# A change to a kernel

A Trainium2 kernel in raw Bass. Each change is traced through the code before it is run; then its result is given, and at the end why.

## The inputs

From the reference program:

~~~python
D_MODEL = 1024
BATCH = 1
SEQ = 512
DEPTH = 1
N_MIXERS = 2
D_RNN = 1280
LRU_BLOCKS = 16
LRU_BLOCK_W = D_RNN // LRU_BLOCKS
CONV_W = 4
LRU_C = 8.0
N_HEADS = 16
N_KV_HEADS = 4
HEAD_DIM = 64
GROUP = N_HEADS // N_KV_HEADS
WINDOW = 128
ATT_BLOCK = WINDOW
Q_DIM = N_HEADS * HEAD_DIM
KV_DIM = N_KV_HEADS * HEAD_DIM
QKV_DIM = Q_DIM + 2 * KV_DIM
N_GROUPS = 4
EXPERTS_PER_GROUP = 8
N_EXPERTS = N_GROUPS * EXPERTS_PER_GROUP
TOP_K = 2
D_EXPERT = 512
MOE_BLOCK = 128
ALPHA = (2 * DEPTH) ** 0.25
BETA = (8 * DEPTH) ** -0.25
LN_EPS = 1e-5
N_REC_LAYERS = (DEPTH + N_MIXERS - 1) // N_MIXERS
N_ATT_LAYERS = DEPTH // N_MIXERS
DEPTH_2 = 2
FOURIER_WIDTH = 512
FOURIER_GROUP = FOURIER_WIDTH // N_GROUPS
CONV_WIDTH = 512
CONV_K = 3
POOL_WIDTH = 512
POOL_GROUP = POOL_WIDTH // N_GROUPS
POOL_WINDOWS = (2, 4, 8, 16)
OUT_GROUP = D_MODEL // N_GROUPS
N_BRANCHES = 3
D_FF = 2816
EPS = 1e-6
OFF_F = 0
OFF_B = OFF_F + FOURIER_WIDTH
OFF_C = OFF_B + CONV_WIDTH
def setup_inputs(seed=0):
    out = dict(first_inputs(seed))
    for name, value in second_inputs(seed + 1).items():
        if name != "x":
            out[name + "_2"] = value
    return out
def setup_inputs(seed=0):
    import zlib
    import numpy as np
    out = dict(_drawn_inputs(seed))
    spreads = {}
    factors = {'rec_b_r': 25.311,
     'rec_b_i': 22.874,
     'moe_b_group': 5.355,
     'moe_b_expert': 4.321,
     'g_ffn1_2': 4.136,
     'pool_scale_2': 22.042,
     'g_ffn2_2': 34.131,
     'g_final_2': 22.911,
     'g_mix_2': 3.591}
    for name, (base, spread) in spreads.items():
        noise = np.random.default_rng([zlib.crc32(name.encode()), seed]).standard_normal(out[name].shape)
        drawn = base * np.exp(spread * noise) if base else spread * noise
        out[name] = __import__('jax').numpy.asarray(drawn.astype(out[name].dtype))
    for name, factor in factors.items():
        out[name] = (out[name] * factor).astype(out[name].dtype)
    return out
~~~

## The kernel

This version passes the check below. Parts that the changes do not touch are left out, as marked.

~~~python
from contextlib import ExitStack
import concourse.bass as bass
from concourse import mybir
F32 = mybir.dt.float32
F32R = mybir.dt.float32r
BF16 = mybir.dt.bfloat16
U32 = mybir.dt.uint32
ALU = mybir.AluOpType
ACT = mybir.ActivationFunctionType
AX_X = mybir.AxisListType.X
P = 128
T = 512
D = 1024
TT = T // P
DT = D // P
# ... lines 16 to 26 left out
FFT = FF // P
LAYERS = 2
# ... lines 29 to 31 left out
W = 1024
# ... lines 33 to 42 left out
PARAM_GROUPS = [("conv_w", CONV_W * RT), ("conv_b", RT), ("b_r", RT), ("b_i", RT), ("lam", RT),
                ("g_ffn1", LAYERS * DT), ("g_mix", LAYERS * DT), ("g_ffn2", LAYERS * DT),
                ("pool_scale", LAYERS * DT), ("g_final", DT), ("w_conv", LAYERS * 3 * 4),
# ... lines 46 to 66 left out
NRAW, NMORE, NLATE, NSPLIT = 5, 9, 1, 4
# ... lines 68 to 72 left out
UP = FFT // 2
CHUNKS = UP // 2
# ... lines 75 to 77 left out
def weight_table(io):
    loads, load_at, blocks, at = [], {}, [], {}
    def fetch(key, *parts):
        load_at[key] = len(loads)
        loads.append(parts)
    def block(key):
        at[key] = len(blocks)
        blocks.append(key)
    def put(key, *parts):
        fetch(key, *parts)
        block(key)
    for j in range(2 * RT):
        put(("in", j), (0, io["rec_in"][j], W))
    for k in range(RT):
        put(("out", k), (0, io["rec_out"][k], W))
    for n in range(NPAIR + 1):
        for h in range(2):
            if n < NPAIR:
                for name in ("moe1", "moe3"):
                    for q in range(4):
                        put((name, 2 * n + h, q), (0, io[name][2 * n + h, q], W))
            if n >= 1:
                for q in range(FET):
                    put(("moe2", 2 * n - 2 + h, q), (0, io["moe2"][2 * n - 2 + h, q], W))
    for l in range(LAYERS):
# ... lines 103 to 110 stand in the diff
                if 2 <= j < 2 * CHUNKS:
                    for q in range(2 * (j % 2), 2 * (j % 2) + 2):
                        c = j // 2 - 1
                        put(("w2", i, c, q), (0, io[f"w2_{name}"][l, 4 * c + q], W))
            for c, q in ((CHUNKS - 1, 0), (CHUNKS - 1, 1), (CHUNKS, 0), (CHUNKS - 1, 2), (CHUNKS - 1, 3), (CHUNKS, 1)):
                put(("w2", i, c, q), (0, io[f"w2_{name}"][l, 4 * c + q], W))
            if name == "a":
                def column(c):
                    put(("win", l, c), (0, io["w_in"][l, c], W))
                def dft(n):
                    col, kts = DFT_CHUNKS[n]
                    width = sum(w for _, w, _ in kts)
                    put(("dft_s", l, n), (0, io["dft_s"][:, col:col + width], width))
                for c in range(4):
                    column(IN_F + c)
                for what in ("c0", "dft_c", "c1", "p0", "c2", "dft_s", "p1", "c3", "p2", "p3"):
                    if what == "dft_c":
                        put(("dft_c", l), (0, io["dft_c"], 2 * P))
                    elif what == "dft_s":
                        dft(0)
                        dft(1)
                    elif what[0] == "c":
# ... lines 133 to 136 left out
                for j in range(DT):
                    put(("small", l, j), (0, io["mix_small"][l, j], 6 * P))
                    for kind in range(3):
                        column(IN_G + kind * DT + j)
                for j in TILES:
                    put(("w_o", l, j), (0, io["w_o"][l, j], W))
    return loads, load_at, blocks, at
def slot_table(loads):
    owner, total, slot, landed, before = {}, [0] * NRAW + [16] * 4 + [0] * (NMORE + NLATE - 4), [], [], []
    for c, parts in enumerate(loads):
# ... lines 147 to 149 left out
        elif c >= N_REC:
# ... lines 151 to 155 left out
        slot.append(i)
        landed.append(total[i])
    return slot, landed, before
# ... lines 159 to 162 left out
def bank_table():
# ... lines 164 to 175 left out
    for o in range(1, 8):
        use(("out", o), "sum", o + 1)
# ... lines 178 to 185 left out
    for n in range(NPAIR + 1):
        for h in range(2):
            if n < NPAIR:
                use(("up", n, h, 0), "sil", 2 * n + h + 1)
                use(("up", n, h, 1), "hd", 2 * n + h + 1)
# ... lines 191 to 200 left out
    for l in range(LAYERS):
        for i in (2 * l, 2 * l + 1):
            for j in range(UP):
                n = UP * i + j
# ... lines 205 to 217 left out
            if i % 2 == 0:
# ... lines 219 to 222 left out
                for what in ("c0", "dft_c", "c1", "p0", "c2", "dft_s", "p1", "c3", "p2", "p3"):
# ... lines 224 to 226 left out
                    elif what == "dft_s":
                        for g in range(4):
                            use(("tm", l, g), "tmc", 4 * l + g + 1)
                    elif what[0] == "c":
# ... lines 231 to 242 left out
                    use(("wo", l, pos), "res", 88 * l + 40 + pos + 1)
    use(("stat", 6), "rs1", 7, 7)
    place, last = {}, {}
    for key, b, name, count in uses:
        place[key] = (b, last.get(b))
        last[b] = (name, count)
    return place
SIGNALS = """acc ahi alo av b_act b_clear b_dve b_pe b_rows b_store b_weight bd c11 c12 c21 c22 cg cleared cm cntok cv cvr
cvv dnm ehi elo fin fin_a fin_g fin_p fo fta ftd fu ga gat gex ghi gl glo gm gr gs hd hh hhi hi hlo htn idx ix
lgc lgm lo lo_pool mm mvp out par pp pr pu pz res ri rkm rout router rows rs1 rs2 rs3 rt1 rtc sc1 sd sg sil sl
smm snap spa spp spr sq sqr srec stm stt sum tbm th tmc tmf tmm tsm turn un used uu vv wsum wt x1d x1g x1t xgf
xgh xgl xhi xhi2 xin xlo xlo0 xn xn2 xnv xr xtn yea yev yhi ylo yy zf zp zz""".split()
def build(nc, io):
    with ExitStack() as ctx:
        def sb(name, shape, dt=F32, into=None):
            return (into or ctx).enter_context(nc.sbuf_tensor(name, shape, dt))
        s = {name: ctx.enter_context(nc.semaphore("s_" + name)) for name in SIGNALS}
        s_raw = [ctx.enter_context(nc.semaphore(f"s_raw{i}")) for i in range(NRAW + NMORE + NLATE)]
# ... lines 261 to 266 stand in the diff
        w_hi = sb("w_hi", [P, NSPLIT, W], F32R)
        w_lo = sb("w_lo", [P, NSPLIT, W], F32R)
        params = sb("params", [P, NPAR])
        consts = sb("consts", [P, NCONST])
        ones = sb("ones", [P, P])
        with ExitStack() as first:
            x_tok = sb("x_tok", [P, TT, D], into=first)
            with ExitStack() as rec:
                xc = sb("xc", [P, RT, T], into=rec)
                bd = sb("bd", [P, 2 * len(BD_PAIRS), P], into=rec)
                x_hi = sb("x_hi", [P, RT, T], F32R, rec)
                x_lo = sb("x_lo", [P, RT, T], F32R, rec)
                gate = sb("gate", [P, 2, T], into=rec)
                hs = sb("hs", [P, RT, T], into=rec)
                xrp = sb("xrp", [P, 2, T + CONV_W - 1], into=rec)
                rg = sb("rg", [P, 2, T], into=rec)
                ig = sb("ig", [P, 2, T], into=rec)
# ... lines 284 to 287 left out
            with ExitStack() as moe:
                raw_more = sb("raw_more", [P, NMORE, W], into=moe)
                gb = sb("gb", [P, 2, D], into=moe)
# ... lines 291 to 313 left out
                with ExitStack():
                    with ExitStack() as router:
                        x1T = sb("x1T", [P, DT, T], into=router)
                    with ExitStack() as branch_only:
                        o_raw = sb("o_raw", [P, W], into=branch_only)
                        o_hi = sb("o_hi", [P, W], F32R, branch_only)
                        o_lo = sb("o_lo", [P, W], F32R, branch_only)
                        xe = sb("xe", [P, 3, D], into=branch_only)
                        ye = sb("ye", [P, 3, D], into=branch_only)
                        xeT_hi = sb("xeT_hi", [P, 2, D], F32R, branch_only)
                        xeT_lo = sb("xeT_lo", [P, 2, D], F32R, branch_only)
                with ExitStack() as combine:
                    ysl = sb("ysl", [P, 2 * TT, D], into=combine)
        g_hi = sb("g_hi", [P, 8, T], F32R)
        g_lo = sb("g_lo", [P, 8, T], F32R)
        raw_late = sb("raw_late", [P, NLATE, W])
        xT = sb("xT", [P, DT, T])
        rsq = sb("rsq", [P, T])
        with ExitStack() as ffn:
            xf_hi = sb("xf_hi", [P, KH, 7 * HALF], F32R, ffn)
            xf_lo = sb("xf_lo", [P, KH, 7 * HALF], F32R, ffn)
            sums = sb("sums", [P, 2, W], into=ffn)
# ... lines 336 to 365 left out
        x1_dram = nc.dram_tensor("x1_rows", (T, D), F32, kind="Internal").ap()
        ys_dram = nc.dram_tensor("y_rows", (2 * T, D), F32, kind="Internal").ap()
# ... lines 368 to 373 left out
        loads, load_at, blocks, at = weight_table(io)
        slot, landed, before = slot_table(loads)
        bank_place = bank_table()
        NCH = len(blocks)
        C_DENSE = N_REC + 12 * NE
        in_used = [0]
        for key in blocks:
            in_used.append(in_used[-1] + (key[0] not in ("AB", "S", "D")))
        block_of = {load_at[key]: c for c, key in enumerate(blocks) if key in load_at}
# ... lines 383 to 386 left out
        def raw_of(k):
            i = slot[k]
# ... lines 389 to 393 left out
        def up_raw(i, j, m, h):
            return raw_of(load_at["up", i, j, m, h])
        def source_of(c):
            key = blocks[c]
            if key[0] == "S":
                return sums[:, key[3], :]
            if key[0] in ("AB", "D"):
                return up_raw(*key[1:], int(key[0] == "D"))
            return raw_of(load_at[key])
        def split_of(c):
            n = W if blocks[c] not in load_at else load_width(load_at[blocks[c]])
            return w_hi[:, c % NSPLIT, 0:n], w_lo[:, c % NSPLIT, 0:n]
        def released(c):
            key = blocks[c]
            if key[0] in ("AB", "S", "D"):
                return s["pr"], 14 * (UP * key[1] + key[2]) + {"AB": 3, "S": 7, "D": 13}[key[0]] + key[3]
            return s["used"], in_used[c + 1]
        def on_pool(c):
            return c < N_REC and c % 3 == 2
        def lo_signal(c):
            n = sum(on_pool(k) for k in range(min(c + 1, N_REC)))
            return (s["lo_pool"], n) if on_pool(c) else (s["lo"], c + 1 - n)
        def raw_free(k):
            if k in block_of:
                return lo_signal(block_of[k])
            _, i, j, m, h = next(key for key in load_at if load_at[key] == k)
            return lo_signal(at["D", i, j, m]) if h else (s["elo"], 2 * (UP * i + j) + 1 + m)
# ... lines 421 to 428 left out
        GLO_FF = [2 * UP * i + 24 * ((i + 1) // 2) for i in range(2 * LAYERS)]
        MIX_ORDER = [("u", 0), ("u", 1), ("u", 2), ("u", 3), ("c", 0), ("c", 1), ("p", 0), ("c", 2), ("f", 0), ("f", 1),
                     ("f", 2), ("f", 3), ("p", 1), ("c", 3), ("p", 2), ("p", 3)] + [("m", j) for j in range(DT)]
        GLO_MIX = [{key: 2 * UP * (2 * l + 1) + 24 * l + n + 1 for n, key in enumerate(MIX_ORDER)} for l in range(LAYERS)]
# ... lines 433 to 435 left out
        for l in range(LAYERS):
# ... lines 437 to 440 left out
        XGF0 = [sum(24 if FORMS[q] else 8 for q in range(p)) for p in range(7)]
        XGL0 = [sum(16 if FORMS[q] else 8 for q in range(p)) for p in range(7)]
        XF = [(0, 1), (1, 3), (3, 5), (5, 7)]
        def ff_pass(i):
            return 3 * (i // 2) + 2 * (i % 2)
        def down_done(i, n):
            c, pos = n // 8, n % 8
            q, second = pos // 2, pos % 2
            if c < CHUNKS - 1:
                return released(at["w2", i, c, q]) if second else (s["wt"], 22 * i + 4 * c + q + 1)
            if second and q % 2:
                return released(at["w2", i, CHUNKS, q // 2])
            return s["wt"], 22 * i + 4 * (CHUNKS - 1) + (1, 2, 3, None, 4, 5, 6)[pos]
        def sync_program(e):
            def load(k):
                if before[k] is not None:
                    e.wait_ge(*raw_free(before[k]))
                elif slot[k] == NRAW + NMORE:
                    e.wait_ge(s["used"], C_DENSE)
                elif slot[k] == NRAW:
                    e.wait_ge(s["ri"], 2 * RT)
                    e.wait_ge(s["ix"], RT)
                for col, src, width in loads[k]:
                    e.dma_start(raw_of(k)[:, col:col + width], src).then_inc(s_raw[slot[k]], 16)
            load(0)
            for n in range(4):
                e.dma_start(hs[:, 2 * n:2 * n + 2, :], io["xT"][:, 2 * n:2 * n + 2, :]).then_inc(s_xt[n], 16)
            for k in range(1, len(loads)):
                load(k)
            for j in range(DT):
# ... lines 471 to 474 left out
                e.dma_start(io["out"][:, j, :], xT[:, j, :]).then_inc(s["out"], 16)
            e.wait_ge(s["out"], 16 * DT)
        def tensor_program(e):
            def weights(key):
                c = at[key]
                e.wait_ge(*lo_signal(c))
                return w_hi[:, c % NSPLIT, :], w_lo[:, c % NSPLIT, :]
            def free_bank(key):
                b, last = bank_place[key]
                if last is not None:
                    e.wait_ge(s[last[0]], last[1])
# ... lines 486 to 490 left out
            def transpose4(src, out):
                for n in range(4):
                    last = e.transpose(out[:, n * P:(n + 1) * P], src(n), ident)
                return last
# ... lines 495 to 503 left out
            def recur(j):
                if j == 0:
                    e.wait_ge(s["bd"], 16)
                pairs = [n for n, (_, jj) in enumerate(BD_PAIRS) if jj == j]
# ... lines 508 to 572 left out
            def up(n, h):
                for m, name in enumerate(("moe1", "moe3")):
                    b = free_bank(("up", n, h, m))
# ... lines 576 to 603 left out
            for n in range(NPAIR + 1):
                for h in range(2):
                    if n < NPAIR:
                        up(n, h)
# ... lines 608 to 663 left out
            def up_pair(i, j):
                n = UP * i + j
                ks = range(KH)
                xs, ys = [None, None], [None, None]
                if j == 0:
                    for k in range(KH):
                        e.wait_ge(s["xgl"], XGL0[ff_pass(i)] + 4 * (k + 1))
# ... lines 671 to 677 left out
                        for m in range(2):
# ... lines 679 to 681 left out
                            f = terms(ys[m], hi[:, T:W], lo[:, T:W], 1, [k], k == 0, k == KH - 1)
                            if k == KH - 1:
                                f.then_inc(s["pr"], 1)
                    statistics(ff_pass(i))
                else:
# ... lines 687 to 690 left out
                    for m in range(2):
                        hi, lo = weights(("AB", i, j, m))
                        b = free_bank(("Y", n, m))
                        terms(b, hi[:, T:W], lo[:, T:W], 1, ks, True, True).then_inc(s["pr"], 1)
                for m in range(2):
                    hi, lo = weights(("S", i, j, m))
                    e.wait_ge(s["snap"], 6 * n + 1 + m)
                    terms(xs[m], hi[:, T:W], lo[:, T:W], 4, ks, False, True).then_inc(s["pr"], 1)
                for m in range(2):
                    hi, lo = weights(("S", i, j, m))
                    b = free_bank(("Z", n, m))
                    terms(b, hi, lo, 3, ks, True, True).then_inc(s["pr"], 1)
                for m in range(2):
                    hi, lo = weights(("D", i, j, m))
# ... lines 705 to 710 left out
                for m in range(2):
                    hi, lo = weights(("D", i, j, m))
                    e.wait_ge(s["c22"], 2 * n + 1 + m)
                    terms(xs[m], hi[:, T:W], lo[:, T:W], 6, ks, False, True).then_inc(s["pr"], 1)
            def down_terms(b, hi, lo, col, first, count, start, stop):
                for k in range(count):
                    a = slice(col + k * P, col + (k + 1) * P)
                    g = first + (k if count == 4 else 2 * k)
# ... lines 719 to 728 left out
            def down_last(i, q):
# ... lines 730 to 737 left out
                if q == 0:
                    e.wait_ge(s["glo"], GLO_FF[i] + 2 * UP)
# ... lines 740 to 742 left out
            def from_xg(key, use, p):
                first = use[0] == "F" and use[2] == 0
                hi, lo = weights(key)
                b = free_bank(use)
                for n, k in enumerate(TILES):
                    if first:
# ... lines 749 to 752 left out
                if first:
                    statistics(p)
            def swiglu(i):
                for j in range(UP):
                    up_pair(i, j)
                    if 2 <= j < 2 * CHUNKS:
                        for q in range(2 * (j % 2), 2 * (j % 2) + 2):
                            down_part(i, j // 2 - 1, q)
                for q in range(KH):
                    down_last(i, q)
            def mixers(l):
# ... lines 764 to 780 left out
                def time_spectra():
                    bs = [free_bank(("tm", l, g)) for g in range(4)]
                    for n, (_, kts) in enumerate(DFT_CHUNKS):
# ... lines 784 to 814 left out
                for j in range(DT):
                    g = j // 2
                    hi, lo = weights(("small", l, j))
                    for kind in range(3):
# ... lines 819 to 822 left out
                        elif kind == 2:
# ... lines 824 to 834 left out
                for pos, j in enumerate(TILES):
                    hi, lo = weights(("w_o", l, j))
                    b = free_bank(("wo", l, pos))
                    for k in range(DT):
                        if pos == 0:
                            e.wait_ge(s["glo"], glo0["m", k])
                        f = mm3(b[:, :], hi[:, k * P:(k + 1) * P], lo[:, k * P:(k + 1) * P], *pair_of(PAIR_M + k),
                                k == 0, k == DT - 1)
                    f.then_inc(s["used"], 1)
            for l in range(LAYERS):
                swiglu(2 * l)
                mixers(l)
                swiglu(2 * l + 1)
            statistics(6)
        def scalar_program(e):
            made = [0]
            def high(c):
# ... lines 852 to 860 stand in the diff
                    if k >= NSPLIT:
                        e.wait_ge(*released(k - NSPLIT))
                    e.activation(split_of(k)[0], source_of(k), ACT.Copy).then_inc(s["hi"], 1)
                    made[0] += 1
            def weights(c):
                while made[0] <= min(c + LOOK, NCH - 1) and blocks[made[0]][0] != "S":
                    high(made[0])
            weights(-LOOK)
            e.dma_start(params[:, :], io["params"]).then_inc(s["par"], 16)
            e.dma_start(consts[:, :], io["consts"]).then_inc(s["par"], 16)
            for k in range(DT):
                if k % 2 == 0:
                    e.wait_ge(s_xt[k // 2], 16)
                e.activation(x_hi[:, k, :], hs[:, k, :], ACT.Copy).then_inc(s["xhi"], 1)
            c8, minus_c8 = lamw[:, 7, :], lamw[:, 0, :]
            def recur(j):
                r = j % 2
# ... lines 878 to 899 left out
            for j in range(RT):
# ... lines 901 to 907 left out
                if j == 0:
                    e.dma_start(bd[:, :, :], io["bd"]).then_inc(s["bd"], 16)
                    e.dma_start(x_tok[:, :, :], io["x"]).then_inc(s["xin"], 16)
# ... lines 911 to 931 left out
            e.dma_start(gb[:, 0, :], io["ln"][0:1, :].partition_broadcast(P)).then_inc(s["router"], 16)
            e.dma_start(gb[:, 1, :], io["ln"][1:2, :].partition_broadcast(P)).then_inc(s["router"], 16)
            e.dma_start(wr[:, :, :], io["wr"]).then_inc(s["router"], 16)
            e.dma_start(br[:, :], io["br"]).then_inc(s["router"], 16)
# ... lines 936 to 959 left out
            def up(n, h):
                rows = slice(h * FIRST, (h + 1) * FIRST)
                for m, name in enumerate(("moe1", "moe3")):
# ... lines 963 to 966 left out
                    if m == 0:
# ... lines 968 to 970 left out
                        e.activation(sil[rows, n % 2, :], bank_of(("up", n, h, 0))[rows, :], ACT.Silu).then_inc(s["sil"], 1)
# ... lines 972 to 985 left out
            for n in range(NPAIR + 1):
                for h in range(2):
                    if n < NPAIR:
                        up(n, h)
# ... lines 990 to 1078 left out
            def split(g, src):
                e.activation(pair_of(g)[0], src, ACT.Copy).then_inc(s["ghi"], 1)
            def up_act(n):
                for h in range(2):
                    e.wait_ge(s["uu"], 2 * n + 1 + h)
                    e.activation(uu[:, n % UP % 2, h, :], uu[:, n % UP % 2, h, :], ACT.Silu).then_inc(s["sl"], 1)
            def up_split(n):
                j = n % UP
                for h in range(2):
                    e.wait_ge(s["mm"], 2 * n + 1 + h)
                    e.activation(g_hi[:, hidden(j) + 2 * h, :], vv[:, n % UP % 2, h, :], ACT.Copy).then_inc(s["ghi"], 1)
            def take(n, key, step, which):
                for m in range(2):
                    e.wait_ge(s["pr"], 14 * n + step + m)
                    if n >= 1:
                        e.wait_ge(s[("c11", "c12", "c22")[which]], 2 * n - 1 + m)
                    e.activation(snap[:, m, which, :], bank_of((key, n, m))[:, 0:HALF], ACT.Copy).then_inc(s["snap"], 1)
# ... lines 1096 to 1102 stand in the diff
            def swiglu(i):
                p = ff_pass(i)
                for j in range(UP):
                    n = UP * i + j
                    last = at["D", i, j, 1]
                    high(at["S", i, j, 1])
                    take(n, "X", 1, 0)
                    if j == 0:
                        root(p)
                    if j in (1, 2):
                        up_act(n - 1)
                    high(last)
                    high_e(n)
                    take(n, "X", 5, 1)
                    if j in (1, 2):
                        up_split(n - 1)
                    take(n, "Z", 7, 2)
                    high(last + 2)
                    if j >= 2:
                        high(last + 4)
                        up_act(n)
                        up_split(n)
                for n in range(DT):
                    if n == 0:
                        high(at["w2", i, CHUNKS - 1, 3])
                    elif n == 2:
                        high(at["w2", i, CHUNKS, 1])
                    elif n >= 4:
                        weights(at["w2", i, CHUNKS, 1] + n - 7)
                    finish(p + 1, n, "res", res_count(i, 8 * (CHUNKS - 1) + n))
            def mixers(l):
# ... lines 1134 to 1159 left out
                for r in range(8):
                    e.wait_ge(*((s["tsm"], 7 * l + r + 1) if r < 7 else released(at["dft_c", l])))
# ... lines 1162 to 1167 left out
                for g in range(4):
                    q = g % 2
                    e.wait_ge(*((s["tmm"], 3 * l + g + 1) if g < 3 else released(at["dft_s", l, 1])))
# ... lines 1171 to 1181 left out
                for j in range(DT):
                    weights(at["small", l, j])
# ... lines 1184 to 1194 left out
            for l in range(LAYERS):
                swiglu(2 * l)
                mixers(l)
                swiglu(2 * l + 1)
# ... lines 1199 to 1201 left out
        def pool_program(e):
# ... lines 1203 to 1292 left out
            with e.If(more != 0):
# ... lines 1294 to 1298 left out
                for x in range(EXTRA):
# ... lines 1300 to 1304 left out
                    for n, (name, q) in enumerate([("moe1", q) for q in range(4)] + [("moe3", q) for q in range(4)]
                                                  + [("moe2", q) for q in range(FET)]):
                        if 12 * x + n >= 1:
                            e.wait_ge(s["b_dve"], b_low(12 * x + n - 1))
                        e.indirect_dma_start(
                            o_raw[:, :], None, io[name + "_rows"], bass.IndirectOffsetOnAxis(ap=widx[:, x, q:q + 1], axis=0),
                            bounds_check=NE * P * 4 - 1, oob_is_err=False).then_inc(s["b_weight"], 16)
                    e.wait_ge(s["b_dve"], 18 * x + 18)
                    e.indirect_dma_start(
                        ys_dram, bass.IndirectOffsetOnAxis(ap=sidx[:, NPAIR + x:NPAIR + x + 1], axis=0), ye[:, 0, :], None,
                        bounds_check=2 * T - 1, oob_is_err=False).then_inc(s["b_store"], 16)
                e.wait_ge(s["b_store"], 16 * EXTRA)
            for i in range(3):
                e.wait_ge(s_scatter[i], scattered(i, NPAIR))
            e.wait_ge(s["used"], C_DENSE)
            e.wait_ge(s["yea"], 2 * NPAIR)
            e.wait_ge(s["yev"], 2 * NPAIR)
            e.memset(sm[:, 29, 0:1], 0.0).then_inc(s["rows"], 1)
# ... lines 1323 to 1335 stand in the diff
                    if 8 * l + Z_FREE[what] + 1 > 0:
                        e.wait_ge(s["zf"], 8 * l + Z_FREE[what] + 1)
                    for a, b in spans:
                        e.memset(z[:, a:b], 0.0).then_inc(s["zp"], 1)
                def conv_branch(i):
                    z = zc[:, i % 2, :]
                    pads(f"c{i}", z, (0, 1), (T + 1, T + 2))
                    e.wait_ge(s["cg"], 4 * l + i + 1)
                    e.wait_ge(s["cvv"], 4 * l + i + 1)
                    e.tensor_tensor(z[:, 1:T + 1], tmp[:, i % 2, :], tmp[:, 2 + i % 2, :], ALU.mult).then_inc(s["zz"], 1)
                    e.wait_ge(s["zf"], 8 * l + Z_ORDER.index(f"c{i}") + 1)
                    e.wait_ge(s["rs3"], p + 1)
                    e.tensor_tensor(tmp[:, i % 2, :], tmp[:, i % 2, :], rsq[:, :], ALU.mult).then_inc(s["cvr"], 1)
                def pool_branch(i):
                    half, w = 1 << i, 2 << i
                    pads(f"p{i}", zc[:, i % 2, :], (0, half), (half + T, T + w))
                e.wait_ge(s["xgl"], XGL0[p] + 8)
                conv_branch(0)
                conv_branch(1)
                pool_branch(0)
                conv_branch(2)
                pool_branch(1)
                conv_branch(3)
                pool_branch(2)
                pool_branch(3)
                for j in range(DT):
                    r = j % 2
                    for kind in (1, 2):
                        e.wait_ge(s["gm"], 24 * l + 3 * j + kind + 1)
                        if kind == 2:
# ... lines 1366 to 1376 stand in the diff
                e.tensor_tensor(xT[:, j, :], xT[:, j, :], rsq[:, :], ALU.mult).then_inc(s["fin_p"], 1)
        def vector_program(e):
            made = [0]
            def low(c):
                while made[0] <= min(c, NCH - 1):
                    k = made[0]
                    if not on_pool(k):
                        hi, lo = split_of(k)
                        e.wait_ge(s["hi"], k + 1)
                        e.tensor_tensor(lo, source_of(k), hi.bitcast(F32), ALU.subtract).then_inc(s["lo"], 1)
                    made[0] += 1
            def weights(c):
                while made[0] <= min(c + LOOK, NCH - 1) and blocks[made[0]][0] != "S":
                    low(made[0])
# ... lines 1391 to 1420 stand in the diff
            e.memset(ones[:, :], 1.0).then_inc(s["cleared"], 1)
            weights(-LOOK)
            for k in range(DT):
                e.wait_ge(s["xhi"], k + 1)
                e.tensor_tensor(x_lo[:, k, :], hs[:, k, :], x_hi[:, k, :].bitcast(F32), ALU.subtract).then_inc(s["xlo0"], 1)
            def conv(j):
                e.wait_ge(s["xr"], j + 1)
                if j == 0:
                    e.wait_ge(s["par"], 32)
                e.tensor_scalar(xc[:, j, :], xrp[:, j % 2, 0:T], par("conv_w", j), par("conv_b", j),
                                ALU.mult, ALU.add).then_inc(s["cv"], 1)
                for k in range(1, CONV_W):
                    e.wait_ge(s["cv"], CONV_W * j + k)
                    e.scalar_tensor_tensor(xc[:, j, :], xrp[:, j % 2, k:k + T], par("conv_w", k * RT + j), xc[:, j, :],
                                           ALU.mult, ALU.add).then_inc(s["cv"], 1)
            def recur(j):
                r = j % 2
# ... lines 1438 to 1484 left out
            for tt in range(TT + 1):
                if tt < TT:
                    for half in range(2):
# ... lines 1488 to 1493 left out
                        e.scalar_tensor_tensor(x, x, ALPHA, b[:, :], ALU.mult, ALU.add).then_inc(s["sum"], 1)
                    e.wait_ge(s["sum"], 2 * tt + 2)
# ... lines 1496 to 1512 left out
            S = lambda n: sm[:, n, :]
# ... lines 1514 to 1528 left out
            step(e.tensor_reduce(S(0), gl, AX_X, ALU.max))
            step(e.tensor_tensor(G(0), gl, gwide(S(0)), ALU.is_equal))
            step(e.tensor_tensor(G(1), G(0), grank, ALU.mult))
            step(e.tensor_reduce(S(1), G(1), AX_X, ALU.max))
            step(e.tensor_tensor(G(2), G(1), gwide(S(1)), ALU.is_equal))
# ... lines 1534 to 1536 left out
            def largest(vals, value, onehot, scratch):
# ... lines 1538 to 1540 left out
                step(e.tensor_reduce(S(4), scratch, AX_X, ALU.max))
                step(e.tensor_tensor(onehot, scratch, wide(S(4)), ALU.is_equal))
            largest(Rt(6), S(5), Rt(7), Rt(0))
# ... lines 1544 to 1546 left out
            largest(Rt(9), S(6), Rt(8), Rt(0))
            e.tensor_tensor(chosen[:, :, :], Rt(7), Rt(8), ALU.add).then_inc(s["idx"], 1)
            e.tensor_tensor(G(3), gl, gwide(S(0)), ALU.subtract).then_inc(s["gat"], 1)
            e.tensor_tensor(S(7), S(6), S(5), ALU.subtract).then_inc(s["gat"], 1)
# ... lines 1551 to 1609 left out
            step(e.tensor_reduce(S(2), G(4), AX_X, ALU.add))
            step(e.reciprocal(S(3), S(2)))
            step(e.tensor_scalar(S(9), S(8), 1.0, None, ALU.add))
            step(e.reciprocal(S(10), S(9)))
            step(e.tensor_tensor(S(11), S(10), S(3), ALU.mult))
            e.tensor_tensor(S(12), S(11), S(8), ALU.mult).then_inc(s["gat"], 1)
# ... lines 1616 to 1629 left out
            def up(n, h):
# ... lines 1631 to 1640 left out
                e.tensor_tensor(hd[rows, n % 2, :], sil[rows, n % 2, :], bank_of(("up", n, h, 1))[rows, :], ALU.mult) \
# ... lines 1642 to 1646 left out
            def down(n, h):
# ... lines 1648 to 1653 left out
                e.tensor_copy(ye[rows, n % 3, T:D], bank_of(("dn", n, h, 1))[rows, :]).then_inc(s["yev"], 1)
            x_turn(0)
            for n in range(NPAIR + 1):
                for h in range(2):
                    if n < NPAIR:
                        up(n, h)
# ... lines 1660 to 1665 left out
            with e.If(more != 0):
# ... lines 1667 to 1670 left out
                for x in range(EXTRA):
# ... lines 1672 to 1693 left out
                    e.tensor_copy(ye[:, 0, T:D], bank[6][:, :]).then_inc(s["b_dve"], 1)
                e.wait_ge(s["b_store"], 16 * EXTRA)
            for tt in range(TT + 1):
                if tt < TT:
# ... lines 1698 to 1701 left out
                    if tt < TT - 1:
                        e.wait_ge(s["rows"], tt + 2)
                        e.scalar_tensor_tensor(x, y1, gate1, x, ALU.mult, ALU.add).then_inc(s["sum"], 1)
                        e.wait_ge(s["sum"], 2 * TT + 2 * tt + 1)
                    else:
                        e.wait_ge(s["rows"], TT + 3)
                    e.scalar_tensor_tensor(x, y2, gate2, x, ALU.mult, ALU.add).then_inc(s["sum"], 1)
                    e.wait_ge(s["sum"], 2 * TT + 2 * tt + (2 if tt < TT - 1 else 1))
# ... lines 1710 to 1759 left out
            for n, j in enumerate(TILES):
# ... lines 1761 to 1766 left out
                if n == 4:
                    weight_sums(0, 0, 0)
            finish(0, DT - 1, "ftd", DT // 2)
            def root(p):
                e.wait_ge(s["stm"], p + 1)
                e.tensor_scalar(rsq[:, :], bank[7][:, :], 1.0 / D, RMS_EPS, ALU.mult, ALU.add).then_inc(s["rs1"], 1)
# ... lines 1773 to 1785 left out
            def scaled(dst, c, use, sem):
                e.wait_ge(*released(c))
                e.tensor_tensor(dst, bank_of(use)[:, :], rsq[:, :], ALU.mult).then_inc(s[sem], 1)
            def first_corner(n):
                for m in range(2):
# ... lines 1791 to 1794 left out
                    e.tensor_tensor((vv[:, n % UP % 2, 0, 0:HALF] if m else uu[:, n % UP % 2, 0, 0:HALF]), bank_of(("Y", n, m))[:, 0:HALF],
                                    snap[:, m, 0, :], ALU.subtract).then_inc(s["c11"], 1)
            def last_corner(n):
                for m in range(2):
                    e.wait_ge(s["pr"], 14 * n + 9 + m)
                    e.wait_ge(s["snap"], 6 * n + 5 + m)
                    e.tensor_tensor((vv[:, n % UP % 2, 1, HALF:T] if m else uu[:, n % UP % 2, 1, HALF:T]), bank_of(("X", n, m))[:, 0:HALF],
                                    snap[:, m, 2, :], ALU.subtract).then_inc(s["c22"], 1)
            def glo_up(n):
                return GLO_FF[n // UP] + 2 * (n % UP)
            def up_first(n):
                for m in range(2):
                    e.wait_ge(s["pr"], 14 * n + 11 + m)
                    e.wait_ge(s["snap"], 6 * n + 3 + m)
                    e.tensor_tensor((vv[:, n % UP % 2, 0, HALF:T] if m else uu[:, n % UP % 2, 0, HALF:T]), bank_of(("Z", n, m))[:, 0:HALF],
                                    snap[:, m, 1, :], ALU.subtract).then_inc(s["c12"], 1)
                e.wait_ge(s["c12"], 2 * n + 1)
                e.tensor_tensor(uu[:, n % UP % 2, 0, :], uu[:, n % UP % 2, 0, :], rsq[:, :], ALU.mult).then_inc(s["uu"], 1)
                for m in range(2):
                    e.wait_ge(s["pr"], 14 * n + 13 + m)
                    e.tensor_tensor((vv[:, n % UP % 2, 1, 0:HALF] if m else uu[:, n % UP % 2, 1, 0:HALF]), bank_of(("X", n, m))[:, 0:HALF],
                                    rsq[:, 0:HALF], ALU.mult).then_inc(s["c21"], 1)
                e.tensor_tensor(uu[:, n % UP % 2, 1, HALF:T], uu[:, n % UP % 2, 1, HALF:T], rsq[:, HALF:T], ALU.mult).then_inc(s["uu"], 1)
            def up_second(n):
                v = vv[:, n % UP % 2, :, :]
# ... lines 1820 to 1823 left out
                for h in range(2):
# ... lines 1825 to 1828 left out
                    e.tensor_tensor(v[:, h, :], v[:, h, :], uu[:, n % UP % 2, h, :], ALU.mult).then_inc(s["mm"], 1)
            def up_split(n):
                for h in range(2):
                    g = hidden(n % UP) + 2 * h
                    lows[0] += 1
                    e.wait_ge(s["ghi"], lows[0])
                    e.tensor_tensor(g_lo[:, g, :], vv[:, n % UP % 2, h, :], g_hi[:, g, :].bitcast(F32), ALU.subtract) \
                        .then_inc(s["glo"], 1)
            def low_e(n):
                for m in range(2):
                    i, j = n // UP, n % UP
                    e.wait_ge(s["ehi"], 2 * n + 1 + m)
                    e.tensor_tensor(e_lo[:, m, :], up_raw(i, j, m, 0)[:, T:W], e_hi[:, m, :].bitcast(F32), ALU.subtract) \
# ... lines 1842 to 1845 left out
            def swiglu(i):
                p = ff_pass(i)
                weight_sums(i, 0, 1)
                for j in range(UP):
                    n = UP * i + j
                    last = at["D", i, j, 1]
                    low(at["S", i, j, 1])
# ... lines 1853 to 1857 left out
                    low(last)
# ... lines 1859 to 1863 left out
                    low(last + 2)
                    last_corner(n)
                    if j < 2:
                        weight_sums(i, j + 1, 0)
                        weight_sums(i, j + 1, 1)
                    else:
                        low(last + 4)
                        up_first(n)
                        c, half = j // 2 - 1, 4 * (j % 2)
                        if j < UP - 1:
                            weight_sums(i, j + 1, 0)
# ... lines 1875 to 1877 left out
                            weight_sums(i, j + 1, 1)
# ... lines 1879 to 1884 left out
                for n in range(DT):
                    if n == 0:
                        low(at["w2", i, CHUNKS - 1, 3])
                    elif n == 2:
                        low(at["w2", i, CHUNKS, 1])
                    elif n >= 4:
                        weights(at["w2", i, CHUNKS, 1] + n - 7)
                    if n == 6 and i % 2 and i + 1 < 2 * LAYERS:
                        weight_sums(i + 1, 0, 0)
                    down(i, 8 * (CHUNKS - 1) + n)
                    finish(p + 1, n, "res", res_count(i, 8 * (CHUNKS - 1) + n))
            def mixers(l):
# ... lines 1897 to 1915 left out
                def conv_branch(i):
# ... lines 1917 to 1930 left out
                    e.wait_ge(*released(cB))
# ... lines 1932 to 1983 left out
                for j in range(DT):
                    r = j % 2
                    weights(at["small", l, j])
                    for kind in range(3):
# ... lines 1988 to 2002 left out
                        elif kind == 1:
# ... lines 2004 to 2008 left out
                for n, j in enumerate(TILES):
                    weights(at["w_o", l, j])
                    if n == 6:
                        weight_sums(2 * l + 1, 0, 0)
                    residual(n, bank_of(("wo", l, n)), released(at["w_o", l, j]), 1.0)
                    finish(p + 1, n, "res", 88 * l + 40 + n + 1)
            for l in range(LAYERS):
                swiglu(2 * l)
                mixers(l)
                swiglu(2 * l + 1)
# ... lines 2019 to 2022 left out
        block = ctx.enter_context(nc.Block())
        @block.sync
        def _(eng):
            sync_program(eng)
        @block.scalar
        def _(eng):
            scalar_program(eng)
        @block.vector
        def _(eng):
            vector_program(eng)
        @block.gpsimd
        def _(eng):
            pool_program(eng)
        @block.tensor
        def _(eng):
            tensor_program(eng)
def dram_views(args):
    io = dict(args)
    for n in ("moe1", "moe3", "moe2"):
        io[n] = args[n].rearrange("(e p c) n -> e c p n", p=P, c=4)
        io[n + "_rows"] = args[n]
    return io
def lay_out(inp):
# ... lines 2046 to 2057 left out
    a["x"] = np.ascontiguousarray(x.reshape(TT, P, D).transpose(1, 0, 2))
# ... lines 2059 to 2061 left out
    a["rec_out"] = f["rec_w_out"][0].reshape(RT, P, D)
# ... lines 2063 to 2072 left out
    a["params"] = np.concatenate([columns(groups[n]) for n, _ in PARAM_GROUPS], axis=1)
# ... lines 2074 to 2077 left out
    for name, src, kt in (("moe1", "moe_w1", DT), ("moe3", "moe_w3", DT), ("moe2", "moe_w2", FET)):
        w = f[src][0]
        a[name] = np.ascontiguousarray(w.reshape(NE, kt, P, -1).transpose(0, 2, 1, 3)).reshape(NE * P * 4, W)
    for s in ("a", "b"):
        for w in ("w1", "w3"):
            a[f"{w}_{s}"] = tiles(f[f"{w}_{s}_2"])
        w2 = tiles(f[f"w2_{s}_2"]).reshape(LAYERS, DT, P, FFT, P)
        parts = []
        for c in range(CHUNKS):
            ks = [2 * c, 2 * c + 1, UP + 2 * c, UP + 2 * c + 1]
            for q in range(KH):
                parts.append(np.concatenate([w2[:, t][:, :, ks].reshape(LAYERS, P, T) for t in (q, q + KH)], axis=2))
        for q in (0, 2):
            parts.append(np.concatenate([w2[:, t][:, :, [UP - 1, FFT - 1]].reshape(LAYERS, P, HALF)
# ... lines 2092 to 2097 left out
    small = [np.concatenate([wf[j], wp[j], tiles(f["w_conv_out_2"])[:, j]], axis=2) for j in range(DT)]
    a["mix_small"] = np.stack(small, axis=1)
# ... lines 2100 to 2121 left out
    for _, kts in DFT_CHUNKS:
        for kt, w, base in kts:
            part = np.zeros((P, w))
            if base:
                part[:] = np.sin(ang[(kt - 2) * P:(kt - 1) * P, :half])
            elif kt < 2:
                part[:, :half + 1] = np.cos(ang[kt * P:(kt + 1) * P])
            else:
                part[0, :half + 1] = (-1.0) ** np.arange(half + 1)
            parts.append(part)
    a["dft_s"] = np.concatenate(parts, axis=1).astype(np.float32)
    return a
def kernel(**inputs):
# ... lines 2135 to 2139 left out
    for name, a in lay_out(inputs).items():
        arrays[f"in_{name}"] = a
        args[name] = nc.dram_tensor(f"in_{name}", a.shape, mybir.dt.from_np(a.dtype), kind="ExternalInput").ap()
    args["out"] = nc.dram_tensor("out_0", (P, DT, T), F32, kind="ExternalOutput").ap()
# ... lines 2144 to 2146 left out
    return got.transpose(2, 1, 0).reshape(1, T, D)
~~~

## The check

Each version is built for the chip and then run in the instruction-level simulator with its race detector on. The run must end, and the outputs must be finite and agree with the reference within bounds. A version can fail by a data race, a semaphore race, a deadlock, NaN or inf, wrong values, a read of memory that it has not written, or a refusal by the build. The simulator fills memory that was never written with NaN and refuses most reads of bytes that still belong to an earlier tile. The race detector takes semaphore waits and drains, with what follows from them, as order. Queue order serves between TensorE's matmuls and transposes, except in the row-tile case below; on another engine it does not order a compute instruction's write after an earlier compute instruction's read, whatever the distance. It also counts as data races, when nothing orders them, two engines on one PSUM bank and 32-partition quadrant, reads included; two matmuls from different row tiles of one tiling mode into one bank and quadrant; and two Pool instructions in which different Q7 cores both read or both write the same 16 partitions, the cores being counted from each operand's start partition. A wait on an engine's compute instruction covers its earlier compute instructions. Most reads of SBUF or PSUM bytes last written under another tensor's name are refused, padding included.

## Change 1, to the kernel above

~~~diff
--- before.py
+++ after.py
@@ -103,8 +103,9 @@
         for i, name in ((2 * l, "a"), (2 * l + 1, "b")):
             for j in range(UP):
                 for m, w in enumerate(("w1", "w3")):
-                    for h in range(2):
-                        fetch(("up", i, j, m, h), (0, io[f"{w}_{name}"][l, j + h * UP], W))
+                    low, high = io[f"{w}_{name}"][l, j], io[f"{w}_{name}"][l, j + UP]
+                    fetch(("up", i, j, m, 0), (0, low, W))
+                    fetch(("up", i, j, m, 1), (0, low[:, 0:T], T), (T, high[:, T:W], T))
                 for kind in ("AB", "S", "D"):
                     for m in range(2):
                         block((kind, i, j, m))
@@ -261,6 +262,7 @@
         s_xt = s_raw[NRAW:NRAW + 4]
         s_y = [ctx.enter_context(nc.semaphore(f"s_y{i}")) for i in range(4)]
         s_gather = [ctx.enter_context(nc.semaphore(f"s_gather{i}")) for i in range(3)]
+        s_sum = [ctx.enter_context(nc.semaphore(f"s_sum{i}")) for i in range(4)]
         s_scatter = [ctx.enter_context(nc.semaphore(f"s_scatter{i}")) for i in range(3)]
         bank = [ctx.enter_context(nc.psum_tensor(f"bank{i}", [P, 512], F32)) for i in range(8)]
         raw = sb("raw", [P, NRAW, W])
@@ -852,9 +854,12 @@
                 while made[0] <= min(c, NCH - 1):
                     k = made[0]
                     kind = blocks[k][0]
-                    if kind in ("S", "D"):
+                    if kind == "S":
                         _, i, j, m = blocks[k]
-                        e.wait_ge(s["wsum"], 8 * (UP * i + j) + {"S": 3, "D": 5}[kind] + m)
+                        e.wait_ge(s["wsum"], 4 * (UP * i + j) + 1 + m)
+                    elif kind == "D":
+                        _, i, j, m = blocks[k]
+                        e.wait_ge(s_sum[2 + m], 16 * (UP * i + j) + 16)
                     else:
                         r = load_at[("up",) + blocks[k][1:] + (0,)] if kind == "AB" else load_at[blocks[k]]
                         e.wait_ge(s_raw[slot[r]], landed[r])
@@ -1096,7 +1101,7 @@
             def high_e(n):
                 for m in range(2):
                     i, j = n // UP, n % UP
-                    e.wait_ge(s["wsum"], 8 * n + 7 + m)
+                    e.wait_ge(s["wsum"], 4 * n + 3 + m)
                     if n >= 1:
                         e.wait_ge(s["pr"], 14 * (n - 1) + 11 + m)
                     e.activation(e_hi[:, m, :], up_raw(i, j, m, 0)[:, T:W], ACT.Copy).then_inc(s["ehi"], 1)
@@ -1323,13 +1328,31 @@
             n = TT - 1
             e.wait_ge(s["sc1"], 1)
             e.tensor_tensor(x_tok[:, n, :], x_tok[:, n, :], ysl[:, 2 * n, :], ALU.add).then_inc(s["rows"], 1)
-            def squares(p):
-                for n in range(1, DT):
+            def squares(p, first, last):
+                for n in range(first, last):
                     e.wait_ge(s["sqr"], 8 * p + n + 1)
                     if n >= 2:
                         e.wait_ge(s["acc"], 7 * p + n - 1)
                     e.tensor_tensor(rsq[:, :], rsq[:, :], sq[:, n % 2, :], ALU.add).then_inc(s["acc"], 1)
-            squares(0)
+            def weight_sums(i, j):
+                n = UP * i + j
+                high = [io[f"{w}_{'ab'[i % 2]}"][i // 2, j + UP] for w in ("w1", "w3")]
+                for m in range(2):
+                    if n >= 1:
+                        k = at["S", (n - 1) // UP, (n - 1) % UP, m]
+                        e.wait_ge(*lo_signal(k))
+                        e.wait_ge(s["wsum"], 4 * (n - 1) + 3 + m)
+                    e.dma_start(sums[:, m, 0:T], high[m][:, 0:T]).then_inc(s_sum[m], 16)
+                for m in range(2):
+                    r = load_at["up", i, j, m, 1]
+                    e.wait_ge(s_raw[slot[r]], landed[r])
+                    e.dma_start(up_raw(i, j, m, 1)[:, 0:T], high[m][:, 0:T], accum_op=ALU.add).then_inc(s_sum[2 + m], 16)
+                for m in range(2):
+                    e.wait_ge(s_sum[m], 32 * n + 16)
+                    e.dma_start(sums[:, m, 0:T], high[m][:, T:W], accum_op=ALU.add).then_inc(s_sum[m], 16)
+            e.wait_ge(s["sum"], 4 * TT - 1)
+            weight_sums(0, 0)
+            squares(0, 1, DT)
             def mixers(l):
                 p = 3 * l + 1
                 def pads(what, z, *spans):
@@ -1366,11 +1389,22 @@
                             e.wait_ge(s["ga"], 16 * l + 2 * j + 1)
                         e.tensor_tensor(tmp[:, 2 + r, :], tmp[:, 2 + r, :], tmp[:, (3 * j + kind) % 2, :], ALU.add) \
                             .then_inc(s["ga"], 1)
-                squares(p + 1)
+                squares(p + 1, 1, 5)
+                e.wait_ge(*released(at["small", l, DT - 1]))
+                weight_sums(2 * l + 1, 0)
+                squares(p + 1, 5, DT)
+            def swiglu(i):
+                for j in range(1, UP):
+                    weight_sums(i, j)
+                p = ff_pass(i) + 1
+                squares(p, 1, 5)
+                if i % 2 and i + 1 < 2 * LAYERS:
+                    weight_sums(i + 1, 0)
+                squares(p, 5, DT)
             for l in range(LAYERS):
-                squares(3 * l + 1)
+                swiglu(2 * l)
                 mixers(l)
-                squares(3 * l + 3)
+                swiglu(2 * l + 1)
             for j in range(2):
                 e.wait_ge(s["fin_a"], j + 1)
                 e.wait_ge(s["rs3"], 7)
@@ -1391,30 +1425,14 @@
             def weight_sums(i, j, part):
                 n = UP * i + j
                 for m in range(2):
-                    ab, cd, to = up_raw(i, j, m, 0), up_raw(i, j, m, 1), sums[:, m, :]
+                    ab, to = up_raw(i, j, m, 0), sums[:, m, :]
                     if part == 0:
-                        for h in range(2):
-                            r = load_at["up", i, j, m, h]
-                            e.wait_ge(s_raw[slot[r]], landed[r])
-                        if n >= 1:
-                            k = at["S", (n - 1) // UP, (n - 1) % UP, m]
-                            e.wait_ge(*lo_signal(k))
-                            e.wait_ge(s["wsum"], 8 * (n - 1) + 7 + m)
-                        e.tensor_tensor(to[:, 0:T], cd[:, 0:T], cd[:, T:W], ALU.add).then_inc(s["wsum"], 1)
-                for m in range(2):
-                    ab, cd, to = up_raw(i, j, m, 0), up_raw(i, j, m, 1), sums[:, m, :]
-                    if part == 0:
-                        e.wait_ge(s["wsum"], 8 * n + 1 + m)
+                        r = load_at["up", i, j, m, 0]
+                        e.wait_ge(s_raw[slot[r]], landed[r])
+                        e.wait_ge(s_sum[m], 32 * n + 32)
                         e.tensor_tensor(to[:, T:W], to[:, 0:T], ab[:, 0:T], ALU.add).then_inc(s["wsum"], 1)
-                for m in range(2):
-                    ab, cd, to = up_raw(i, j, m, 0), up_raw(i, j, m, 1), sums[:, m, :]
-                    if part == 1:
-                        e.wait_ge(s["wsum"], 8 * n + 1 + m)
-                        e.tensor_tensor(cd[:, 0:T], ab[:, 0:T], cd[:, 0:T], ALU.add).then_inc(s["wsum"], 1)
-                for m in range(2):
-                    ab, cd, to = up_raw(i, j, m, 0), up_raw(i, j, m, 1), sums[:, m, :]
-                    if part == 1:
-                        e.wait_ge(s["wsum"], 8 * n + 3 + m)
+                    else:
+                        e.wait_ge(s["wsum"], 4 * n + 1 + m)
                         e.wait_ge(*lo_signal(at["AB", i, j, m]))
                         e.tensor_tensor(ab[:, T:W], to[:, T:W], ab[:, T:W], ALU.add).then_inc(s["wsum"], 1)
             e.memset(xrp[:, :, 0:CONV_W - 1], 0.0).then_inc(s["cleared"], 1)
~~~

### Trace

1. Hunks in order.
- `weight_table`: load ("up",i,j,m,1) becomes two DMA parts, columns 0:T of tile j and T:W of tile j+UP.
- `s_sum`: four new semaphores.
- scalar `high`: S waits `wsum` at 4n+1+m; D waits `s_sum[2+m]` at 16n+16, where n = UP*i+j.
- `high_e`: `wsum` 4n+3+m.
- Pool `squares(p, first, last)` and the new `weight_sums(i, j)`: DMAs into `sums[:, m, 0:T]` and into `up_raw(i,j,m,1)[:, 0:T]`, on `s_sum`.
- Pool `mixers`, `swiglu` and the main loop: calls placed between squares.
- vector `weight_sums`: four adds per m become two; it waits `s_sum[m]` at 32n+32.

2. Arithmetic. Name tile j [A|B] and tile j+UP [C|D]. Before: sums[0:T]=C+D, sums[T:W]=A+C+D, cd[0:T]=A+C, ab[T:W]=A+B+C+D. After: the load gives [A|D], and the accumulate of `high[m][:, 0:T]` makes A+C. `sums` gets C, then D is added. The two vector adds are unchanged. Values agree.

3. Load counts. `load` issues each part with `.then_inc(s_raw[slot[k]], 16)`, so up-h1 now adds 32. The line forming `total` in `slot_table` is left out, but the loop takes `parts`. Every wait for that load uses `landed[r]`. The next load into the slot follows lo of D, which follows the accumulate, so no later increment can meet that wait. The local names `low` and `high` in `weight_table` are used only there.

4. Legality. The Trainium skill's DMA page ties accumulate during DMA to SWDGE, which is Pool; the new accumulates are on `e` in `pool_program`, and the raw and sums tiles default to F32. That page also warns that an accumulate needs a wait for the earlier DMA on the same bytes. For up-h1 there is the `s_raw[slot[r]]` wait; for sums, `e.wait_ge(s_sum[m], 32 * n + 16)`. Closed.

5. `sums` reuse. Before the n DMA, Pool waits `lo_signal` of S(n-1,m) and `wsum` 4(n-1)+3+m. Lo of S follows hi of S, so both readers of `sums[:, m, :]` are done. The `to[:, T:W]` add has completed, since hi of S waited on it, and part 1 read `to[:, T:W]` before the second signal. Vector's next write to T:W waits 32n+32, later still. No data race there.

6. First use of `sums`: does it cover live bytes of the earlier scope? `e.wait_ge(s["sum"], 4 * TT - 1)` is 15. Vector makes 8 in the first token loop, then 2+2+2+1 = 7, giving 15, so the last `y2` read is finished. The tensors between `gb` and the nested scopes are left out, so the exact overlap cannot be formed.

7. `wsum` counts. Part 0 gives 4n+1 and 4n+2; part 1 gives 4n+3 and 4n+4. S waits 4n+1+m and `high_e` waits 4n+3+m. Vector calls keep part 0 before part 1. Consistent.

8. Semaphore `s_sum[m]`. For n it rises to 32n+16, Pool waits, then to 32n+32, vector waits. The n+1 DMA is issued after lo of S(n), which follows the vector wait. Each increment is ordered against each wait.

9. Semaphore `s_sum[2+m]`. Each n has one accumulate of 16. The only wait is scalar's `e.wait_ge(s_sum[2 + m], 16 * (UP * i + j) + 16)` before hi of D. Question: is accumulate n+1 issued only after accumulate n is known complete? Pool itself never waits on `s_sum[2+m]`, so the order must come through scalar's D(n) wait. Pool's waits before accumulate n+1 are lo of S(n), `wsum` 4n+3+m and `s_raw` of up(n+1,m,1).
- lo of S(n): scalar runs `high(at["S", i, j, 1])`, then `take`, then `high(last)`. S precedes the D wait, so it orders nothing.
- `wsum` 4n+3+m: it waits only `wsum` and lo of AB, before D.
- That leaves the load's slot.

10. Slots. `raw_more` belongs to the closed `moe` scope, so the feed-forward has `raw` (5) and `raw_late` (1), six in all. The rotation lines are left out; six in turn is the natural reading. A middle trip, j>=3: four up loads and two w2 loads per trip are six loads, so up(j,m,1) reuses the slot of up(j-1,m,1). Its release is `lo_signal(at["D", i, j, m])` for j-1, which follows scalar's D wait. Ordered in the steady state.

11. First trips. For j=0 and 1 no w2 loads are added (`2 <= j`). Loads: up(0) is L0..L3, up(1) is L4..L7, up(2) is L8..L11. With six slots in turn, up(1,m=0,h=1) is L5, in a sixth slot not holding any load of up(0). On that reading sync reaches L5 without needing elo(0) or D(0); the first load needing up(0) is L6, in the slot of L0. So, on that reading, Pool can issue accumulate n=1, m=0 after lo of S(0) while scalar is still in `take(0, "X", 1, 0)` and `root`, before its wait `s_sum[2] >= 16`.

For m=1, L7 needs L1 freed, which is lo of D(0,m=0). That does not include scalar's wait for D(0,m=1) on `s_sum[3]`. For n=2, m=0, L9 needs L3 freed, D(0,m=1), not D(1). The gap recurs.

12. Can queue order close it? The DMA page says each engine posts its own +1, that two DMAs from one issuer are not ordered in completion, and that two in flight on one semaphore can satisfy a wait before the first has landed. Here accumulate 0 and accumulate 1 both raise `s_sum[2]`, and the wait for 16 can be met by increments of either. squares(0) waits `sqr` and `acc` only. In time accumulate 0 is likely long done, so the values would be right, but no printed wait proves it.

13. Across stages. For i=1, Pool waits `released(at["small", l, DT - 1])` first, far after the last D of swiglu(0). For i+1 after odd i, squares(p,1,5) need `sqr` from `finish`, after all D waits in scalar. Both are ordered.

14. Deadlock. At odd i, vector waits `s_sum` at n==6. Pool then needs `sqr` up to n=4 and up loads that reuse the first four w2 tail slots, low'd by `low(at["w2", i, CHUNKS - 1, 3])` at n=0. In mixers the vector wait at n==6 needs the slot of w_o 5, already split. No cycle.

15. Weighing. Arithmetic, legality and the sums buffer close. The one open point is `s_sum[2+m]` in the first trips of a swiglu, where two accumulates share a semaphore and neither a Pool wait nor the slot rotation orders them. It would be met at swiglu(0), n=0 to 1. It relies on six slots in rotation, whose lines are left out. The forecast is a semaphore race on scalar's wait for `s_sum[2]` at 16.

Verdict before the run: it fails with a semaphore race (chance of passing: 32 in 100).

### Result

The version passed the check. It also gave the right result on a Trainium2 chip.

## Why change 1 passed

A near version failed with a data race:

~~~text
RaceCondition: Single-core race (core 0)
WRITE(sums) without proper synchronization with prior op READ(ysl) which is DVE instruction #741, but this WRITE is only synchronized with DVE instructions through #740. The current op is SDMA packets on SWDGE queue 0 (qPoolDynamic) engines 0,1,2,3,4,5,6,7,8,9,10,11,12,13,14,15 (#36 on engine 0).
[cut]
~~~

From that version to this one:

~~~diff
--- before.py
+++ after.py
@@ -1351,4 +1351,5 @@
                     e.wait_ge(s_sum[m], 32 * n + 16)
                     e.dma_start(sums[:, m, 0:T], high[m][:, T:W], accum_op=ALU.add).then_inc(s_sum[m], 16)
+            e.wait_ge(s["sum"], 4 * TT - 1)
             weight_sums(0, 0)
             squares(0, 1, DT)
~~~

The easiest place to break is the first Pool DMA into `sums`. The near version lacks only `e.wait_ge(s["sum"], 4 * TT - 1)`. Its message reports that WRITE against a READ of `ysl` by DVE #741, ordered only through #740, so `sums` shares bytes with the closed `ysl`. The unordered read is likely vector's `y1` add at tt = 2. The wait is 15: 8 increments in the first token loop, then 2+2+2+1, the last being vector's last `y2` add.

The second risk is `s_sum[2+m]`, raised once per n without a Pool wait. The printed order covers it. The `sums` accumulate of D is issued after both `up_raw` accumulates on the same queue. By the Trainium skill's DMA page, SWDGE posts +1 from all 16 engines, and each increment lands only after that engine's earlier writes. So `e.wait_ge(s_sum[m], 32 * n + 32)` on vector implies that both accumulates of n and their increments have landed. Vector's add, then hi and lo of S(n), and Pool's `e.wait_ge(*lo_signal(k))` carry this to the accumulates of n+1. That the race detector reasons this way is inferred from the pass.

The trace in hindsight. Steps 9, 11 to 12 and 15 went wrong. Step 9 held that lo of S(n) "orders nothing", because scalar's D wait comes later. It did not ask what stands behind lo of S: vector's 32n+32 wait on a `sums` DMA issued after the accumulates. The `wsum` 4n+3+m wait, which step 9 also set aside, follows the same vector wait, so step 15 is wrong that no Pool wait orders the two accumulates. Step 12 quoted the rule on two DMAs in flight sharing a semaphore, but accumulate 0 has landed before accumulate 1 is issued; the strongly ordered increments on all 16 engines show it.

Step 11 also errs for m=1 on its own six slots: L6 needs `s["elo"]`, which follows `high_e`, after `high(last)` with both D waits, and L7 follows L6 on sync.

The passing version therefore has no such fault. Step 6 named and counted the right wait, but left the overlap open; the near version's message confirms it.

To carry over. When SWDGE DMAs share a semaphore across trips, check whether a later DMA on the same queue and all 16 engines is waited on in full, since its strongly ordered increments cover the earlier writes. When Pool becomes the first writer of a buffer over a closed scope, check its wait for the last reader there.
